# A change to a kernel

A Trainium2 kernel in raw Bass. Each change is traced through the code before it is run; then its result is given, and at the end why.

## The inputs

From the reference program:

~~~python
D_MODEL = 1024
BATCH = 1
SEQ = 256
DEPTH = 2
N_MIXERS = 2
N_A = (DEPTH + 1) // 2
N_B = DEPTH // 2
SSM_EXPAND = 2
D_INNER = SSM_EXPAND * D_MODEL
SSM_HEAD_DIM = 64
SSM_HEADS = D_INNER // SSM_HEAD_DIM
SSM_GROUPS = 8
SSM_HPG = SSM_HEADS // SSM_GROUPS
SSM_STATE = 128
CONV_K = 4
CONV_DIM = D_INNER + 2 * SSM_GROUPS * SSM_STATE
SSM_IN_DIM = D_INNER + CONV_DIM + SSM_HEADS
NORM_GROUP = D_INNER // SSM_GROUPS
CHUNK = 128
DT_MIN = 0.001
DT_MAX = 0.1
MLA_HEADS = 16
Q_LORA = 384
KV_LORA = 256
QK_NOPE = 64
QK_ROPE = 32
V_DIM = 64
QK_DIM = QK_NOPE + QK_ROPE
MLA_IN_DIM = Q_LORA + KV_LORA + QK_ROPE
ROPE_THETA = 10000.0
Q_BLOCK = 128
D_FF = 2816
EPS = 1e-6
DEPTH_2 = 1
CHUNK_2 = 64
MLSTM_HEADS = 4
MLSTM_HD = D_MODEL // MLSTM_HEADS
MLSTM_W = MLSTM_HEADS * MLSTM_HD
DIFF_HEADS = 8
DIFF_HD = D_MODEL // (2 * DIFF_HEADS)
DIFF_W = DIFF_HEADS * 2 * DIFF_HD
RET_HEADS = 4
RET_HD = D_MODEL // RET_HEADS
RET_W = RET_HEADS * RET_HD
N_IN = sum(IN_SIZES)
def setup_inputs(seed=0):
    out = dict(first_inputs(seed))
    for name, value in second_inputs(seed + 1).items():
        if name != "x":
            out[name + "_2"] = value
    return out
def setup_inputs(seed=0):
    import zlib
    import numpy as np
    out = dict(_drawn_inputs(seed))
    spreads = {}
    factors = {'mla_q_a_norm': 6.337,
     'mla_q_norm': 6.525,
     'mla_k_norm': 6.452,
     'diff_lambda_2': 5.429,
     'diff_subln_2': 2.903}
    for name, (base, spread) in spreads.items():
        noise = np.random.default_rng([zlib.crc32(name.encode()), seed]).standard_normal(out[name].shape)
        drawn = base * np.exp(spread * noise) if base else spread * noise
        out[name] = __import__('jax').numpy.asarray(drawn.astype(out[name].dtype))
    for name, factor in factors.items():
        out[name] = (out[name] * factor).astype(out[name].dtype)
    return out
~~~

## The kernel

This version passes the check below. Parts that the changes do not touch are left out, as marked.

~~~python
import math
from contextlib import ExitStack
import numpy as np
import concourse.bass as bass
from concourse import mybir
FP32 = mybir.dt.float32
FP32R = mybir.dt.float32r
I32 = mybir.dt.int32
ALU = mybir.AluOpType
ACT = mybir.ActivationFunctionType
AX = mybir.AxisListType
P = 128
SEQ = 256
NT = SEQ // P
DM = 1024
KD = DM // P
EPS = 1e-6
# ... lines 18 to 20 left out
SLOTS = 3
BLK = 2048
# ... lines 23 to 26 left out
CONV_K = 4
MH, QL, KVL, DN, DR, DV = 16, 384, 256, 64, 32, 64
DQ = DN + DR
HR = DR // 2
# ... lines 31 to 33 left out
LH, LD = 4, 256
LDV = LD + 1
DH, DHD = 8, 64
# ... lines 37 to 44 left out
LINE = 512
# ... lines 46 to 56 left out
class Chain:
    def __init__(self, eng, sem):
        self.eng, self.sem, self.n = eng, sem, 0
    def mark(self, ins):
        ins.then_inc(self.sem, 1)
        self.n += 1
    def wait(self):
        self.eng.wait_ge(self.sem, self.n)
    def link(self, ins):
        self.mark(ins)
        self.wait()
def build(nc, x, positions, norm_w, ffn_w_gate, ffn_w_up, ffn_w_down, ssm_w_in, ssm_conv_w,
# ... lines 69 to 73 left out
    with ctx:
# ... lines 75 to 119 left out
        N = {}
# ... lines 121 to 167 left out
        NB = len(blocks)
        raw = [sb(f"raw{s}", [P, BLK], align=LINE) for s in range(SLOTS)]
        whi = [sb(f"whi{s}", [P, BLK], FP32R, align=LINE) for s in range(SLOTS)]
        wlo = [sb(f"wlo{s}", [P, BLK], FP32R, align=LINE) for s in range(SLOTS)]
        raw_loaded = [sem(f"raw_loaded{s}") for s in range(SLOTS)]
        hi_done, lo_done, block_used = sem("hi_done"), sem("lo_done"), sem("block_used")
        xs_ = sb("x_sb", [P, NT, DM])
        xn = sb("xn", [P, NT, DM])
# ... lines 176 to 198 left out
        PS = ctx.enter_context(nc.psum_tensor("PS", [P, 8, 512], FP32))
        psD = PS[:, 0:4, :]
# ... lines 201 to 205 left out
        pe_own, act_own, dve_own, pool_own = (sem(f"{e}_own") for e in ("pe", "act", "dve", "pool"))
# ... lines 207 to 213 left out
        var = sb("var", [P, NT])
        rstd = sb("rstd", [P, NT])
# ... lines 216 to 220 left out
        F, S_N, S_X = sems("ffn", F_NAMES), sems("norm", N_NAMES), sems("scaled", S_NAMES)
        quarter_done, x_added = sem("quarter_done"), sem("x_added")
        BY_HALF = [(0, 0), (1, 0), (0, 1), (1, 1)]
        BY_TILE = [(0, 0), (0, 1), (1, 0), (1, 1)]
# ... lines 225 to 231 left out
        def load_block(sp, b, n, it=0):
            if n >= SLOTS or not isinstance(it, int):
                sp.wait_ge(lo_done, n + 1 - SLOTS + SLOTS * it)
            for place, src in b.loads:
                sp.dma_start(place(raw[n % SLOTS]), src).then_inc(raw_loaded[n % SLOTS], 16)
        def split_hi(act, n, it=0):
            s, size = n % SLOTS, blocks[n].size
            act.wait_ge(raw_loaded[s], 32 * (n // SLOTS + 1) + 32 * it)
            if n >= SLOTS or not isinstance(it, int):
                act.wait_ge(block_used, n + 1 - SLOTS + SLOTS * it)
            act.activation(whi[s][:, 0:size], raw[s][:, 0:size], ACT.Copy).then_inc(hi_done, 1)
        def split_lo(dve, n, it=0):
            s, size = n % SLOTS, blocks[n].size
            dve.wait_ge(hi_done, n + 1 + SLOTS * it)
            dve.tensor_tensor(wlo[s][:, 0:size], raw[s][:, 0:size], whi[s][:, 0:size].bitcast(FP32),
                              ALU.subtract).then_inc(lo_done, 1)
        def wait_block(pe, n, it=0):
            pe.wait_ge(lo_done, n + 1 + SLOTS * it)
        def wait_high(pe, n, it=0):
            pe.wait_ge(hi_done, n + 1 + SLOTS * it)
# ... lines 252 to 255 left out
        def by_high(pe, o, lh, ll, rh, start):
            pe.matmul(o, lh, rh, start=start, stop=False)
            pe.matmul(o, ll, rh, start=False, stop=False)
        def mul_rows(pe, n, it, k0, nk, width, banks, first, last, Xh=XTh, Xl=XTl, ready=None, part=None):
            s, part = n % SLOTS, part or range(nk)
            wait_high(pe, n, it)
            for k in part:
                if ready is not None:
                    pe.wait_ge(*ready(k0 + k))
                sl = slice(k * width, (k + 1) * width)
                for t in range(NT):
                    ts_ = slice(t * P, (t + 1) * P)
                    by_high(pe, banks[t], Xh[:, k0 + k, ts_], Xl[:, k0 + k, ts_], whi[s][:, sl], first and k == 0)
            wait_block(pe, n, it)
            for k in part:
                sl = slice(k * width, (k + 1) * width)
                for t in range(NT):
                    m = pe.matmul(banks[t], Xh[:, k0 + k, t * P:(t + 1) * P], wlo[s][:, sl], start=False,
                                  stop=last and k == nk - 1)
            if part[-1] == nk - 1:
                m.then_inc(block_used, 1)
            return m
        def mul_out_part(pe, n, lefts, t, k, first, last, bank=lambda t, c: psD[:, 2 * t + c, :], halves=(0, 1)):
            s, (lh, ll) = n % SLOTS, lefts[k]
            for c in halves:
# ... lines 281 to 286 stand in the diff
                for c in range(2):
                    for k in range(2):
                        for t in range(NT):
                            m = mul_out_part(pe, n, lefts, t, k, first, last, bank, (c,))
                    m.then_inc(*((by_half, 1) if c == 0 else (block_used, 1)))
                return m
            s = n % SLOTS
            wait_high(pe, n, it)
            for k in range(2):
                for t in range(NT):
                    for c in range(2):
                        sl = slice(k * DM + c * 512, k * DM + (c + 1) * 512)
                        by_high(pe, bank(t, c), lefts[k][0](t), lefts[k][1](t), whi[s][:, sl], first and k == 0)
            wait_block(pe, n, it)
            for k in range(2):
                for t in range(NT):
                    for c in range(2):
                        sl = slice(k * DM + c * 512, k * DM + (c + 1) * 512)
                        m = pe.matmul(bank(t, c), lefts[k][0](t), wlo[s][:, sl], start=False, stop=last and k == 1)
            m.then_inc(block_used, 1)
            return m
        def last_product(pe, n, lefts, order, norm=None):
            wait_block(pe, n)
            for q, (t, c) in enumerate(order):
# ... lines 311 to 314 left out
                m.then_inc(*((quarter_done, 1) if q < 3 else (block_used, 1)))
# ... lines 316 to 322 left out
        def mul_features(pe, n, bank, it=0):
# ... lines 324 to 332 left out
            m.then_inc(block_used, 1)
# ... lines 334 to 460 left out
        GATE, UP = PS[:, 6:8, :], PS[:, 4:6, :]
# ... lines 462 to 513 left out
        def ffn_dve(dve, i, at, norm):
# ... lines 515 to 524 left out
            def gated(j, ready, free=None, up=UP):
                if free is not None:
                    dve.wait_ge(F["al_done"], free)
                dve.wait_ge(block_used, ready)
                dve.tensor_reduce(out=ff_a[:, :, :], in_=halves_of(up), axis=AX.X, op=ALU.add)\
                   .then_inc(F["up_summed"], 1)
                dve.wait_ge(F["silu_done"], f0 + j + 1)
                dve.wait_ge(F["up_summed"], f0 + j + 1)
                dve.tensor_tensor(flat(ff_a), flat(ff_a), flat(ff_s), ALU.mult).then_inc(F["a_done"], 1)
# ... lines 534 to 557 left out
        def hi_upto(act, at, n):
            while at.n <= min(n, NB - 1):
                split_hi(act, at.n)
                at.n += 1
        def lo_upto(dve, at, n):
            while at.n <= min(n, NB - 1):
                split_lo(dve, at.n)
                at.n += 1
# ... lines 566 to 596 left out
        def norm_act(act, i, col, Xh=XTh):
            S = S_N
# ... lines 599 to 608 left out
        def start_act(act, at):
            S, half = S_N, BLK // 2
# ... lines 611 to 625 left out
        def start_dve(dve, at):
            half = BLK // 2
# ... lines 628 to 638 left out
        def variance(dve, i):
            dve.wait_ge(S_N["sq_done"], NT * (i + 1))
            dve.tensor_scalar(var[:, :], stat[:, :], 1.0 / DM, EPS, ALU.mult, ALU.add).then_inc(S_N["var_done"], 1)
        def rstd_tables(dve, i):
            dve.wait_ge(S_N["rstd_done"], i + 1)
            dve.tensor_scalar(rstd_half[:, :], rstd[:, :], 0.5, None, ALU.mult).then_inc(S_N["half_done"], 1)
# ... lines 645 to 648 left out
        def x_low(dve, i, col, c, Xh=XTh, Xl=XTl):
# ... lines 650 to 654 left out
        def norm_dve(dve, i, col, add, at=None, upto=None, Xh=XTh, Xl=XTl):
            for q in range(3):
                add(q)
            x_low(dve, i, col, 0, Xh, Xl)
            add(3)
            if upto is not None:
                lo_upto(dve, at, upto)
            variance(dve, i)
            if upto is not None:
                rstd_tables(dve, i)
            x_low(dve, i, col, 1, Xh, Xl)
            if upto is None:
                rstd_tables(dve, i)
# ... lines 668 to 684 left out
            for k in range(KD):
                act.wait_ge(S_X["scaled_done"], s0 + k + 1)
                act.activation(XTh[:, k, :], scaled_x(i, k), ACT.Copy).then_inc(S_X["h_done"], 1)
# ... lines 688 to 695 stand in the diff
                        k = 2 * b + c
# ... lines 697 to 721 stand in the diff
        ang = sb("ang", [P, NT, HR])
        turns = sb("turns", [P, NT, HR])
        trig = sb("trig", [P, 2, NT, HR])
# ... lines 725 to 773 left out
        A = sems("ssm", "in xb e dq dt dta dtN coln acc tap silu turned nat z b masked e_done m dx y y_read yz sq var r gs "
# ... lines 775 to 783 left out
        def ssm_pe(pe):
# ... lines 785 to 885 left out
            for g in range(SSM_G):
# ... lines 887 to 889 left out
                left = [(lambda t, k=k: gTh[:, k, t * P:(t + 1) * P], lambda t, k=k: gTl[:, k, t * P:(t + 1) * P])
# ... lines 891 to 895 left out
        def conv_act(act, S, i, n, tiles, taps, bias, prev):
            if n is not None:
# ... lines 898 to 900 left out
                for c in range(2):
                    m = act.activation(conv_acc[:, i % 2, c, :], features(i)[:, c, :], ACT.Identity,
                                       scale=taps(tiles[c], CONV_K - 1), bias=bias(tiles[c]))
# ... lines 904 to 921 left out
        def ssm_act(act, at):
# ... lines 923 to 956 left out
            def high(g):
                act.wait_ge(A["gt"], g + 1)
                for c in range(2):
                    k = 2 * g + c
                    act.activation(gTh[:, k, :], psG[:, g % 2, c * SEQ:(c + 1) * SEQ], ACT.Copy,
                                   scale=cols[0][:, 112 + k:113 + k]).then_inc(A["gh"], 1)
# ... lines 963 to 1150 left out
        def mla_tables_pool(pool, own):
# ... lines 1152 to 1159 left out
            pool.affine_select(out=notyet[:, 2 * P:TRI], in_=notyet[:, 2 * P:TRI], compare_op=ALU.is_ge, fill=-BIG,
                               base=0, pattern=[[-1, P]], channel_multiplier=1).then_inc(M["mask"], 1)
# ... lines 1162 to 1204 left out
        def mla_pe(pe):
# ... lines 1206 to 1215 left out
            def q_part(g, part):
                mul_rows(pe, N[f"q{g}"], 0, 0, 3, 4 * DQ, [Q_BANKS[g][:, t, 0:4 * DQ] for t in range(NT)], True, True,
                         Xh=cTh, Xl=cTl, ready=lambda k: (M["cl"], k + 1), part=part)
            def kv_part(g, part):
                mul_rows(pe, N[f"kv{g}"], 0, 3, 2, 4 * (DN + DV), [KV_BANKS[g][:, t, :] for t in range(NT)], True, True,
                         Xh=cTh, Xl=cTl, ready=lambda k: (M["cl"], k + 1), part=part)
            def turn_heads(kind, g, half, bank):
# ... lines 1223 to 1230 left out
                src = k_of(g) if kind == "k" else q_of(g)
# ... lines 1232 to 1344 left out
        def mla_act(act, at):
# ... lines 1346 to 1377 left out
            def turned(kind, g, half, bank):
# ... lines 1379 to 1381 left out
                act.activation(dst[:, h:h + 2, :], PS[0:DQ, bank, :].rearrange("p (h n) -> p h n", h=2), ACT.Copy,
                               scale=q_gain[:, 0:1] if kind == "q" else 1.0).then_inc(M["tc"], 1)
# ... lines 1384 to 1456 left out
        def mla_dve(dve, at, own):
# ... lines 1458 to 1460 left out
            dve.tensor_scalar(mvar[:, 0, :], mss[:, 0, :], 1.0 / QL, EPS, ALU.mult, ALU.add).then_inc(M["var"], 1)
# ... lines 1462 to 1500 left out
            dve.tensor_scalar(mvar[:, 2, :], mss[:, 2, :], 1.0 / DR, EPS, ALU.mult, ALU.add).then_inc(M["var"], 1)
# ... lines 1502 to 1539 left out
            def out_done(g):
                hs = slice(4 * g, 4 * g + 4)
# ... lines 1542 to 1546 left out
            for h in range(MH + 2):
                if h < MH:
# ... lines 1549 to 1551 left out
                    for t, sl in enumerate((slice(0, P), slice(P, TRI))):
                        m = dve.tensor_tensor_reduce(out=sS[:, h % 2, sl], in0=psG[:, 0, sl], in1=notyet[:, sl],
                                                     scale=1.0, scalar=-3.0e38, op0=ALU.add, op1=ALU.max,
                                                     accum_out=mx[:, h % 2, t:t + 1])
                    own.link(m)
                    dve.tensor_scalar(nmx[:, h % 2, :], mx[:, h % 2, :], -DQ ** -0.5, None, ALU.mult).then_inc(M["nm"], 1)
# ... lines 1558 to 1597 left out
        def mla_pool(pool, own):
            half = neghalf[:, 0:1]
# ... lines 1600 to 1651 left out
        Y = sb("Y", [P, NT, DM], where=b2)
        GT = sb("GT", [P, NT, DM], where=b2)
        HTh = sb("HTh", [P, KD, SEQ], FP32R, where=b2, align=LINE)
        HTl = sb("HTl", [P, KD, SEQ], FP32R, where=b2, align=LINE)
        gain_row = sb("gain_row", [P, DM], where=b2)
# ... lines 1657 to 1671 left out
        zss = sb("zss", [P, NT, 2], where=b2)
        zvar = sb("zvar", [P, NT, 2], where=b2)
# ... lines 1674 to 1677 left out
        with ExitStack() as sub:
# ... lines 1679 to 1681 left out
            AWT = sb("AWT", [P, TRI], where=sub)
            RV = sb("RV", [P, NT, DM], where=sub)
        b2.close()
        later = notyet
# ... lines 1686 to 1696 stand in the diff
                pe.wait_ge(*wait(pair))
            mul_rows(pe, n0 + k, 0, 4 * h, 4, 512, [psD[:, 2 * pair + t, :] for t in range(NT)], h == 0, h == 1)
        def scores_T(pe, h):
# ... lines 1700 to 1725 left out
        def b2_pe(pe):
# ... lines 1727 to 1731 left out
            for i in range(8):
                if i >= 3:
                    pe.wait_ge(B["tap"], max(i - 3, 1))
                if i == 3:
                    pe.wait_ge(B["cp"], 1)
                if i:
                    mul_features(pe, N["mqk"] + i, psD[:, FEATURE_BANK[i % 4], :])
                if i == 7:
                    pe.wait_ge(B["gr"], 1)
# ... lines 1741 to 1747 left out
            mul_rows(pe, N["mv_rest"], 0, 0, 4, 512, [psD[:, b, :] for b in (1, 2)], True, False)
            mul_rows(pe, N["mv_rest"] + 1, 0, 4, 4, 512, [psD[:, b, :] for b in (1, 2)], False, True)
            pe.wait_ge(B["silu"], 8)
            pe.wait_ge(B["gcol"], 1)
            for h in range(LH):
# ... lines 1753 to 1757 left out
                half_chunk(pe, N["mo"], h, lambda q: (B["cp"], 2))
                pe.wait_ge(B["W"], h + 1)
                pe.wait_ge(B["cp"], 2)
                pe.wait_ge(B["vone"], 1)
# ... lines 1762 to 1773 stand in the diff
                if i >= 4:
                    pe.wait_ge(B["fcp"], i - 3)
                mul_pairs(pe, N["dqk"] + i, pair_banks(i))
            def diff_scores(h):
                if h:
                    pe.wait_ge(B["dm"], h)
                for c in range(2):
                    ps = slice(c * DHD, (c + 1) * DHD)
# ... lines 1782 to 1787 stand in the diff
                if c == 0:
                    pe.wait_ge(B["fcp"], 8)
                    diff_scores(0)
            for h in range(DH + 2):
# ... lines 1792 to 1797 stand in the diff
                    pe.wait_ge(B["atc"], g + 1)
                    if g:
                        pe.wait_ge(B["h"], LH + g)
# ... lines 1801 to 1803 left out
                    pe.matmul(psS[:, P:2 * P], AWT[:, 2 * P:TRI], v[:, 1, :], start=False, stop=True).then_inc(B["o"], 1)
                if 1 <= h <= DH:
                    pe.wait_ge(B["aw"], h)
# ... lines 1807 to 1816 stand in the diff
                if i >= 4:
                    pe.wait_ge(B["fcp"], 8 + i - 3)
                mul_pairs(pe, N["rqk"] + i, pair_banks(i))
            for h in range(LH):
# ... lines 1821 to 1823 left out
                scores_T(pe, h).then_inc(B["s"], 1)
                half_chunk(pe, N["rg"], h, lambda q: (B["fcp"], 15 + q))
                pe.wait_ge(B["W"], LH + h + 1)
# ... lines 1827 to 1840 stand in the diff
        def values_act(act, at, n, dst):
            for c in range(2):
                hi_upto(act, at, n + 2 * c + 3)
                act.wait_ge(block_used, n + 2 * c + 2)
                act.activation(dst(c), PS[:, 2 * c:2 * c + 2, :] if dst(c).shape[-1] == 512 else
                               PS[:, 2 * c:2 * c + 2, :].rearrange("p t (h n) -> p t h n", h=2), ACT.Copy)\
                   .then_inc(B["cp"], 1)
        def gate_act(act, at, n, c, func, free):
            hi_upto(act, at, n + 2 * c + 3)
            act.wait_ge(block_used, n + 2 * c + 2)
            if free is not None:
                act.wait_ge(*free)
            act.activation(GT[:, :, c * 512:(c + 1) * 512], PS[:, 2 * c:2 * c + 2, :], func).then_inc(B["gev"], 1)
# ... lines 1854 to 1868 left out
        def features_dve(dve, at, n):
            for i in range(8):
                lo_upto(dve, at, n + i + 2)
                dve.wait_ge(block_used, n + i + 1)
                dve.tensor_reduce(out=QK[:, 2 * i:2 * i + 2, :], in_=pair_banks(i).rearrange("p c (h n) -> p c n h", h=2),
                                  axis=AX.X, op=ALU.add).then_inc(B["fcp"], 1)
        def retention_values(act, c):
            act.wait_ge(block_used, N["rv"] + 4 * c + 2)
            act.activation(RV[:, :, c * 512:(c + 1) * 512], PS[:, 2:4, :], ACT.Copy).then_inc(B["cp"], 1)
        def b2_act(act, at):
# ... lines 1879 to 1883 left out
            act.wait_ge(block_used, N["mv"] + 2)
            for t in range(NT):
                m = act.activation(Vh[:, t, 0:2, 0:LD], psG[:, t, :].rearrange("p (h n) -> p h n", h=2), ACT.Copy,
                                   scale=rstd[:, t:t + 1])
            m.then_inc(B["cp"], 1)
            hi_upto(act, at, N["if"] + 2)
            n = N["mqk"]
            for i in range(9):
                hi_upto(act, at, n + i + 2)
                if i == 1:
                    act.wait_ge(B["x0"], 1)
                    act.activation(grow[:, G_E, :], grow[:, G_Q, :], ACT.Exp, scale=-1.0).then_inc(B["e"], 1)
# ... lines 1896 to 1898 left out
                if i == 6:
                    act.wait_ge(B["gr"], 1)
                    act.activation(grow[:, G_LN, :], grow[:, G_Q, :], ACT.Exp, scale=-1.0).then_inc(B["e"], 1)
                    act.wait_ge(B["lam"], 1)
                    act.activation(lsum[:, :], lsum[:, :], ACT.Exp).then_inc(B["lam"], 1)
                conv_act(act, B, i, (n + i if i else N["mqk0"]) if i < 8 else None, (2 * i, 2 * i + 1), b2_taps,
                         lambda ct: 0.0, QK[:, 2 * (i - 1):2 * i, :] if i else None)
            hi_upto(act, at, N["mv_rest"] + 3)
            act.wait_ge(block_used, N["mv_rest"] + 2)
            act.activation(Vh[:, :, 2:4, 0:LD], PS[:, 1:3, :].rearrange("p t (h n) -> p t h n", h=2), ACT.Copy)\
               .then_inc(B["cp"], 1)
            for h in range(LH):
                hi_upto(act, at, N["mo"] + h + 2)
                act.wait_ge(B["seg"], h + 1)
                act.activation(gate_w[:, :], gate_w[:, :], ACT.Exp, scale=-1.0).then_inc(B["w"], 1)
# ... lines 1914 to 1922 stand in the diff
            for h in range(DH + 1):
                hi_upto(act, at, filled(h))
                if h < DH:
                    act.wait_ge(B["nm"], h + 1)
                    for t, sl in enumerate((slice(0, P), slice(P, TRI))):
                        for c in range(2):
                            act.activation(U[:, h % 2, c, sl], U[:, h % 2, c, sl], ACT.Exp, scale=DHD ** -0.5,
                                           bias=dnm[:, h % 2, t, c:c + 1],
                                           accum_out=dsum[:, h % 2, t, c:c + 1]).then_inc(B["de"], 1)
                if h in (2, 8):
                    c = h // 8
                    act.wait_ge(block_used, N["gd"] + 4 * c + 2)
                    act.wait_ge(B["yv"], 1)
                    act.activation(GT[:, :, c * 512:(c + 1) * 512], PS[:, 0:2, :], ACT.Sigmoid).then_inc(B["gev"], 1)
                if h == 5:
                    retention_values(act, 0)
                if h >= 1:
                    g = h - 1
                    act.wait_ge(B["at"], g + 1)
                    if g:
                        act.wait_ge(B["o"], LH + g)
# ... lines 1944 to 1952 stand in the diff
                act.activation(rdec[:, h, :], gate_w[:, :], ACT.Exp,
                               scale=math.log(1.0 - 2.0 ** (-5.0 - h))).then_inc(B["rtab"], 1)
            features_act(act, at, N["rqk"])
            for h in range(LH):
                hi_upto(act, at, N["rg"] + h + 2)
# ... lines 1958 to 1968 stand in the diff
            for q, (t, c) in enumerate(BY_TILE):
# ... lines 1970 to 1991 stand in the diff
                sl = slice(h * 512, (h + 1) * 512)
                dve.scalar_tensor_tensor(out=xs_[:, t, sl], in0=xn[:, t, sl], scalar=post_rstd[:, t:t + 1],
                                         in1=xs_[:, t, sl], op0=ALU.mult, op1=ALU.add).then_inc(x_added, 1)
            return add
        def post_pool(pool, i):
            for t in range(NT):
                pool.wait_ge(B["zvar"], NT * i + t + 1)
                pool.tensor_tensor(post_rstd[:, t:t + 1], var[:, t:t + 1], neghalf[:, 0:1], ALU.pow).then_inc(B["zr"], 1)
        def head_variance_dve(dve, i, width):
            dve.wait_ge(B["sq"], NT * (i + 1))
            dve.tensor_scalar(ovar[:, i, :], oss[:, i, :], 1.0 / width, EPS, ALU.mult, ALU.add).then_inc(B["var"], 1)
        def head_norm_dve(dve, own, i, width, eps_scale=None):
            if eps_scale is None:
                head_variance_dve(dve, i, width)
            else:
# ... lines 2007 to 2009 left out
                dve.tensor_scalar(ovar[:, i, :], ovar[:, i, :], 1.0 / width, EPS, ALU.mult, ALU.add).then_inc(B["var"], 1)
            dve.wait_ge(B["r"], i + 1)
        def gate_out_dve(dve, first):
            for c in range(2):
                dve.wait_ge(B["gev"], first + c)
                dve.tensor_tensor(xn[:, :, c * 512:(c + 1) * 512], xn[:, :, c * 512:(c + 1) * 512],
                                  GT[:, :, c * 512:(c + 1) * 512], ALU.mult).then_inc(B["hs"], 1)
        def b2_dve(dve, at, own):
# ... lines 2018 to 2023 left out
            def lambda_input():
# ... lines 2025 to 2028 left out
                dve.tensor_reduce(out=lsum[:, :], in_=ff_a[:, 0, 0:2 * DHD].rearrange("p (k n) -> p k n", k=2), axis=AX.X,
                                  op=ALU.add).then_inc(B["lam"], 1)
                own.link(dve.tensor_scalar(sub_row[:, :], sub_row[:, :], 1.0 - LAM_INIT, None, ALU.mult))
            def gate_input():
                dve.wait_ge(block_used, N["if"] + 1)
# ... lines 2034 to 2051 left out
            def gate_sums():
# ... lines 2053 to 2057 left out
                dve.tensor_tensor(grow[:, G_Q, :], grow[:, G_B, :], grow[:, G_CM, :], ALU.add).then_inc(B["gr"], 1)
# ... lines 2059 to 2075 left out
            for h in range(LH + 1):
# ... lines 2077 to 2086 left out
                if h:
# ... lines 2088 to 2096 left out
                    for t in range(NT):
                        m = dve.tensor_scalar(xn[:, t, g * LD:(g + 1) * LD], PS[:, 6 + t, 0:LD], den[:, 2, t:t + 1], None,
                                              ALU.mult)
                    m.then_inc(B["h"], 1)
                if h < LH:
                    dve.wait_ge(B["w"], h + 1)
                    if h:
                        dve.wait_ge(B["o"], h)
                    dve.scalar_tensor_tensor(out=W[:, :], in0=psG[:, 0, 0:TRI], scalar=LD ** -0.5, in1=gate_w[:, :],
                                             op0=ALU.mult, op1=ALU.mult).then_inc(B["W"], 1)
# ... lines 2107 to 2113 stand in the diff
            dve.wait_ge(B["gev"], 4)
            dve.tensor_tensor(Y[:, :, :].rearrange("p t n -> p (t n)"), flatD, GT[:, :, :].rearrange("p t n -> p (t n)"),
                              ALU.mult).then_inc(B["yv"], 1)
            dve.wait_ge(B["dtab"], 2)
# ... lines 2118 to 2121 left out
            dve.wait_ge(B["lam"], 2)
# ... lines 2123 to 2125 left out
            lo_upto(dve, at, N["dv"] + 5)
            for h in range(DH + 3):
                if h < DH:
                    slope = 2.0 ** (-8.0 * (h + 1.0) / DH)
                    dve.wait_ge(B["ssq"], h + 1)
                    if h >= 2:
                        dve.wait_ge(B["aw"], h - 1)
# ... lines 2133 to 2136 left out
                    dve.tensor_reduce(out=dmx[:, h % 2, 0, :], in_=U[:, h % 2, :, 0:P], axis=AX.X, op=ALU.max)\
                       .then_inc(B["dm"], 1)
                    own.link(dve.tensor_reduce(out=dmx[:, h % 2, 1, :], in_=U[:, h % 2, :, P:TRI], axis=AX.X, op=ALU.max))
                    dve.wait_ge(B["dm"], h + 1)
                    dve.tensor_scalar(dnm[:, h % 2, :, :], dmx[:, h % 2, :, :], -DHD ** -0.5, None, ALU.mult)\
                       .then_inc(B["nm"], 1)
                if h >= 3:
                    head_variance_dve(dve, LH + h - 3, P)
                if 1 <= h <= DH:
                    g, u = h - 1, (h - 1) % 2
                    dve.wait_ge(B["de"], 4 * g + 4)
                    own.mark(dve.reciprocal(dinv[:, g % 4, :], dsum[:, u, :, 0]))
# ... lines 2149 to 2153 left out
                    for t, sl in enumerate((slice(0, P), slice(P, TRI))):
                        m = dve.scalar_tensor_tensor(out=AW[:, sl], in0=U[:, u, 1, sl], scalar=dmix[:, t:t + 1],
                                                     in1=U[:, u, 0, sl], op0=ALU.mult, op1=ALU.add)
                    m.then_inc(B["aw"], 1)
                if h >= 3:
                    g = h - 3
                    dve.wait_ge(B["r"], LH + g + 1)
                    own.link(dve.tensor_tensor(ors[:, LH + g, :], ors[:, LH + g, :], dinv[:, g % 4, :], ALU.mult))
                    for t in range(NT):
                        m = dve.scalar_tensor_tensor(out=xn[:, t, g * P:(g + 1) * P], in0=psS[:, t * P:(t + 1) * P],
                                                     scalar=ors[:, LH + g, t:t + 1], in1=sub_row[:, :],
# ... lines 2165 to 2171 stand in the diff
            lo_upto(dve, at, N["rg"] + 1)
            dve.wait_ge(B["rtab"], LH + 1)
            own.link(dve.scalar_tensor_tensor(out=rdec[:, :, :], in0=rdec[:, :, :], scalar=LD ** -0.5,
                                              in1=causal[:, :].unsqueeze(1).to_broadcast([P, LH, TRI]),
                                              op0=ALU.mult, op1=ALU.mult))
            for h in range(LH + 1):
                if h < LH:
                    dve.wait_ge(B["s"], LH + h + 1)
                    if h:
                        dve.wait_ge(B["o"], LH + DH + h)
                    dve.tensor_tensor(W[:, :], psG[:, 0, 0:TRI], rdec[:, h, :], ALU.mult).then_inc(B["W"], 1)
                if h:
                    g = h - 1
                    head_norm_dve(dve, own, LH + DH + g, LD)
                    for t in range(NT):
                        m = dve.tensor_scalar(xn[:, t, g * LD:(g + 1) * LD], PS[:, 6 + t, 0:LD],
                                              ors[:, LH + DH + g, t:t + 1], None, ALU.mult)
                    m.then_inc(B["h"], 1)
# ... lines 2190 to 2207 stand in the diff
            dve.wait_ge(B["gev"], gev)
            own.link(dve.tensor_tensor(GT[:, :, :].rearrange("p t n -> p (t n)"), flatD,
                                       GT[:, :, :].rearrange("p t n -> p (t n)"), ALU.mult))
            dve.tensor_tensor(Y[:, :, :], Y[:, :, :], GT[:, :, :], ALU.add).then_inc(B["yv"], 1)
        def b2_pool(pool, own):
            for h in range(LH):
                pool.wait_ge(B["var"], h + 1)
                pool.tensor_tensor(ors[:, h, :], ovar[:, h, :], neghalf[:, 0:NT], ALU.pow).then_inc(B["r"], 1)
            pool.wait_ge(B["o"], LH)
            pool.iota(dist[:, 0:P], [[-1, P]], base=0, channel_multiplier=1, allow_small_or_imprecise_dtypes=True)\
                .then_inc(B["dtab"], 1)
            pool.iota(dist[:, P:TRI], [[-1, SEQ]], base=P, channel_multiplier=1, allow_small_or_imprecise_dtypes=True)\
                .then_inc(B["dtab"], 1)
            for g in range(DH):
                i = LH + g
                pool.wait_ge(B["var"], i + 1)
                pool.tensor_tensor(ors[:, i, :], ovar[:, i, :], neghalf[:, 0:NT], ALU.pow).then_inc(B["r"], 1)
            pool.wait_ge(B["h"], LH + DH)
# ... lines 2226 to 2229 left out
            pool.tensor_scalar(gate_w[:, :], gate_w[:, :], 0.0, None, ALU.max).then_inc(B["rtab"], 1)
            for h in range(LH):
                i = LH + DH + h
                pool.wait_ge(B["var"], i + 1)
# ... lines 2234 to 2237 left out
        def _(sp):
# ... lines 2239 to 2253 left out
            def first_block(k, nk, done):
                v = ffn_w_gate[0, 0].rearrange("(c p) n -> p c n", p=P)
                sp.dma_start(raw[0][:, k * FCH:(k + nk) * FCH].rearrange("p (k n) -> p k n", n=FCH),
                             v[:, k:k + nk, 0:FCH]).then_inc(done, 16)
# ... lines 2258 to 2263 left out
            for src, r, at in NROW[1:]:
                sp.dma_start(rows[r][at:at + src.shape[0], :], src).then_inc(s_rows, 16)
# ... lines 2266 to 2303 left out
        def _(pool):
# ... lines 2305 to 2310 left out
            pool.affine_select(out=ident[:, :], in_=ident[:, :], compare_op=ALU.not_equal, fill=1.0,
                               base=0, pattern=[[-1, P]], channel_multiplier=1).then_inc(s_const, 1)
# ... lines 2313 to 2354 left out
        def _(dve):
# ... lines 2356 to 2368 left out
            norm_dve(dve, 1, 8, add_ffn(dve, 1, 0), at, N["z"] + 1, X1h, X1l)
            ssm_dve(dve, at, own)
            norm_dve(dve, 2, 16, adds(dve, 2, BY_HALF, N["ssm_out"] + 8, lambda t: 1.0))
            ffn_dve(dve, 1, at, 2)
            norm_dve(dve, 3, 24, add_ffn(dve, 3, 1))
            ffn_dve(dve, 2, at, 3)
            norm_dve(dve, 4, 32, add_ffn(dve, 4, 2), at, N["cq"] + 1)
            mla_dve(dve, at, own)
            norm_dve(dve, 5, 40, adds(dve, 5, BY_HALF, N["mla_out"] + 4, lambda t: 1.0))
# ... lines 2378 to 2386 stand in the diff
        def _(pe):
            own = Chain(pe, pe_own)
            pe.wait_ge(s_const, 4)
# ... lines 2390 to 2418 left out
~~~

## The check

Each version is built for the chip and then run in the instruction-level simulator with its race detector on. The run must end, and the outputs must be finite and agree with the reference within bounds. A version can fail by a data race, a semaphore race, a deadlock, NaN or inf, wrong values, a read of memory that it has not written, or a refusal by the build. The simulator fills memory that was never written with NaN and refuses most reads of bytes that still belong to an earlier tile. The race detector takes semaphore waits and drains, with what follows from them, as order. Queue order serves between TensorE's matmuls and transposes, except in the row-tile case below; on another engine it does not order a compute instruction's write after an earlier compute instruction's read, whatever the distance. It also counts as data races, when nothing orders them, two engines on one PSUM bank and 32-partition quadrant, reads included; two matmuls from different row tiles of one tiling mode into one bank and quadrant; and two Pool instructions in which different Q7 cores both read or both write the same 16 partitions, the cores being counted from each operand's start partition. A wait on an engine's compute instruction covers its earlier compute instructions. Most reads of SBUF or PSUM bytes last written under another tensor's name are refused, padding included.

## Change 1, to the kernel above

~~~diff
--- before.py
+++ after.py
@@ -281,6 +281,22 @@
                 sl = slice(k * DM + c * 512, k * DM + (c + 1) * 512)
                 m = mm3(pe, bank(t, c), lh(t), ll(t), whi[s][:, sl], wlo[s][:, sl], first and k == 0, last and k == 1)
             return m
+        def mul_out_held(pe, n, lefts, cells, hold):
+            s = n % SLOTS
+            wait_high(pe, n)
+            for part in (cells[0:2], cells[2:4]):
+                if part == cells[2:4]:
+                    pe.wait_ge(*hold)
+                for k in range(2):
+                    for t, c in part:
+                        sl = slice(k * DM + c * 512, k * DM + (c + 1) * 512)
+                        by_high(pe, psD[:, 2 * t + c, :], lefts[k][0](t), lefts[k][1](t), whi[s][:, sl], k == 0)
+            wait_block(pe, n)
+            for k in range(2):
+                for t, c in cells:
+                    sl = slice(k * DM + c * 512, k * DM + (c + 1) * 512)
+                    m = pe.matmul(psD[:, 2 * t + c, :], lefts[k][0](t), wlo[s][:, sl], start=False, stop=False)
+            m.then_inc(block_used, 1)
         def mul_out(pe, n, it, lefts, first, last, bank=lambda t, c: psD[:, 2 * t + c, :], by_half=None):
             if by_half:
                 wait_block(pe, n, it)
@@ -688,8 +704,8 @@
         def norm_pool(pool, i):
             pool.wait_ge(S_N["var_done"], i + 1)
             pool.tensor_tensor(rstd[:, :], var[:, :], neghalf[:, 0:NT], ALU.pow).then_inc(S_N["rstd_done"], 1)
-        def left_pe(pe, S, src, ready):
-            for b in range(4):
+        def left_pe(pe, S, src, ready, blocks_of=range(4)):
+            for b in blocks_of:
                 pe.wait_ge(*ready(b))
                 for c in range(2):
                     for t in range(NT):
@@ -697,25 +713,29 @@
                         m = pe.transpose(flatG[:, (2 * k + t) * P:(2 * k + t + 1) * P], src[:, t, k * P:(k + 1) * P],
                                          ident[:, :])
                 m.then_inc(S["lt"], 1)
-        def left_act(act, S, Xh, base=0):
-            for b in range(4):
+        def left_act(act, S, Xh, base=0, blocks_of=range(4)):
+            for b in blocks_of:
                 act.wait_ge(S["lt"], base + b + 1)
                 act.activation(Xh[:, 2 * b:2 * b + 2, :], PS[:, 4 + b, :].rearrange("p (k n) -> p k n", k=2), ACT.Copy)\
                    .then_inc(S["lh"], 1)
-        def left_dve(dve, S, Xh, Xl, base=0):
-            for b in range(4):
+        def left_dve(dve, S, Xh, Xl, base=0, blocks_of=range(4)):
+            for b in blocks_of:
                 dve.wait_ge(S["lh"], base + b + 1)
                 dve.tensor_tensor(Xl[:, 2 * b:2 * b + 2, :], PS[:, 4 + b, :].rearrange("p (k n) -> p k n", k=2),
                                   Xh[:, 2 * b:2 * b + 2, :].bitcast(FP32), ALU.subtract).then_inc(S["ll"], 1)
-        def project_pe(pe, S, n, Xh, Xl, base=0, by_tile=None, by_half=None):
+        def project_pe(pe, S, n, Xh, Xl, base, cells, hold, turn_rest=None, by_tile=None, by_half=None):
             for b in range(4):
                 pe.wait_ge(S["ll"], base + b + 1)
                 left = [(lambda t, k=k: Xh[:, k, t * P:(t + 1) * P], lambda t, k=k: Xl[:, k, t * P:(t + 1) * P])
                         for k in (2 * b, 2 * b + 1)]
-                if by_tile and b == 3:
+                if b == 0:
+                    mul_out_held(pe, n, left, cells, hold)
+                    if turn_rest is not None:
+                        turn_rest()
+                elif by_tile and b == 3:
                     last_product(pe, n + b, left, by_tile)
                 else:
-                    mul_out(pe, n + b, 0, left, b == 0, b == 3, by_half=by_half if b == 3 else None)
+                    mul_out(pe, n + b, 0, left, False, b == 3, by_half=by_half if b == 3 else None)
         posi = sb("posi", [P, NT], I32)
         posf = sb("posf", [P, NT])
         freq = sb("freq", [P, HR])
@@ -1686,11 +1706,19 @@
         grow = Y[0:LH, :, :].rearrange("p t (r n) -> p (t r) n", n=SEQ)
         G_F, G_E, G_LN, G_D, G_Q, G_I, G_B, G_CM = range(8)
         B = sems("b2", "in x0 e gr gcolt gcol acc tap silu cp gev vone hs yv fcp s seg w W o sq var r h "
-                       "lt lh ll dm nm de aw at atc ssq lam dtab rtab zsq zvar zr half")
+                       "lt lh ll dm nm de aw at atc ssq lam dtab rtab zsq zvar zr half y1")
         def chunk(pe, n, pair):
             banks = [psD[:, 2 * pair + t, :] for t in range(NT)]
             mul_rows(pe, n, 0, 0, 4, 512, banks, True, False)
             mul_rows(pe, n + 1, 0, 4, 4, 512, banks, False, True)
+        def gate_chunks(pe, n, gev, turns):
+            for k in range(4):
+                if k % 2 == 0:
+                    pe.wait_ge(B["gev"], gev + k // 2)
+                if k == 3:
+                    turns()
+                mul_rows(pe, n + k, 0, 4 * (k % 2), 4, 512, [psD[:, 2 * (k // 2) + t, :] for t in range(NT)],
+                         k % 2 == 0, k % 2 == 1)
         def half_chunk(pe, n0, k, wait):
             pair, h = k // 2, k % 2
             if h == 0:
@@ -1762,12 +1790,8 @@
                 if h:
                     pe.wait_ge(B["h"], h)
                 values_T(pe, h, LDV).then_inc(B["o"], 1)
-            for c in range(2):
-                pe.wait_ge(B["gev"], 1 + c)
-                chunk(pe, N["gm"] + 2 * c, c)
-            left_pe(pe, B, xn, lambda b: (B["hs"], b // 2 + 1))
-            pe.wait_ge(B["gev"], 4)
-            project_pe(pe, B, N["mlstm_out"], HTh, HTl)
+            gate_chunks(pe, N["gm"], 1, lambda: left_pe(pe, B, xn, lambda b: (B["hs"], b // 2 + 1)))
+            project_pe(pe, B, N["mlstm_out"], HTh, HTl, 0, BY_TILE, (B["gev"], 4))
             for i in range(8):
                 if i == 2:
                     pe.wait_ge(B["yv"], 1)
@@ -1782,6 +1806,8 @@
                     pe.matmul(psG[:, c, 0:P], QK[ps, h, 0:P], QK[ps, KD + h, 0:P], start=True, stop=True)
                     m = pe.matmul(psG[:, c, P:TRI], QK[ps, h, P:SEQ], QK[ps, KD + h, :], start=True, stop=True)
                 m.then_inc(B["ssq"], 1)
+            def turn_heads_of(of):
+                left_pe(pe, B, xn, lambda b: (B["h"], LH + 2 * b + 2), of)
             for c in range(2):
                 pe.wait_ge(B["fcp"], 7 + c)
                 chunk(pe, N["dv"] + 2 * c, c)
@@ -1792,6 +1818,9 @@
                 if h < DH:
                     if h:
                         diff_scores(h)
+                if h == DH + 1:
+                    pe.wait_ge(B["dm"], DH)
+                    turn_heads_of(range(2))
                 fill_steps(pe, h)
                 if h >= 2:
                     g = h - 2
@@ -1807,10 +1836,9 @@
                     for c in range(3):
                         m = pe.transpose(psT[:, c * P:(c + 1) * P], AW[:, c * P:(c + 1) * P], ident[:, :])
                     m.then_inc(B["at"], 1)
-            left_pe(pe, B, xn, lambda b: (B["h"], LH + 2 * b + 2))
+            turn_heads_of(range(2, 3))
             pe.wait_ge(B["gev"], 6)
-            pe.wait_ge(B["cp"], 6)
-            project_pe(pe, B, N["diff_out"], HTh, HTl, 4)
+            project_pe(pe, B, N["diff_out"], HTh, HTl, 4, BY_TILE, (B["cp"], 6), lambda: turn_heads_of(range(3, 4)))
             for i in range(8):
                 if i == 2:
                     pe.wait_ge(B["yv"], 2)
@@ -1827,14 +1855,12 @@
                 if h:
                     pe.wait_ge(B["h"], LH + DH + h)
                 values_T(pe, h, LD, RV).then_inc(B["o"], 1)
-            for c in range(2):
-                pe.wait_ge(B["gev"], 7 + c)
-                chunk(pe, N["gr"] + 2 * c, c)
-            left_pe(pe, B, xn, lambda b: (B["hs"], 2 + b // 2 + 1))
-            pe.wait_ge(B["gev"], 10)
-            project_pe(pe, B, N["ret_out"], HTh, HTl, 8, by_half=B["half"])
-            left_pe(pe, B, Y, lambda b: (B["yv"], 3 + b // 2))
-            project_pe(pe, B, N["y_out"], HTh, HTl, 12, by_tile=BY_TILE)
+            gate_chunks(pe, N["gr"], 7, lambda: left_pe(pe, B, xn, lambda b: (B["hs"], 2 + b // 2 + 1)))
+            project_pe(pe, B, N["ret_out"], HTh, HTl, 8, BY_TILE, (B["gev"], 10), by_half=B["half"])
+            def turn_y(of):
+                left_pe(pe, B, Y, lambda b: (B["yv"], 3 + b), of)
+            turn_y(range(2))
+            project_pe(pe, B, N["y_out"], HTh, HTl, 12, BY_HALF, (B["y1"], 1), lambda: turn_y(range(2, 4)), by_tile=BY_TILE)
             turn_x(pe, 7, 0)
         def b2_taps(ct, j):
             return cols[2][:, j * 2 * KD + ct:j * 2 * KD + ct + 1]
@@ -1914,9 +1940,10 @@
                 squares_act(act, h, LD, [PS[:, 6, 0:LD], PS[:, 7, 0:LD]])
                 if h % 2:
                     gate_act(act, at, N["mo"], h // 2, ACT.Sigmoid, None)
-            for c in range(2):
-                gate_act(act, at, N["gm"], c, ACT.Sigmoid, (B["hs"], c + 1))
+            gate_act(act, at, N["gm"], 0, ACT.Sigmoid, (B["hs"], 1))
+            hi_upto(act, at, N["mlstm_out"])
             left_act(act, B, HTh)
+            gate_act(act, at, N["gm"], 1, ACT.Sigmoid, (B["hs"], 2))
             hi_upto(act, at, N["mlstm_out"] + 4)
             features_act(act, at, N["dqk"])
             values_act(act, at, N["dv"], lambda c: V[:, :, c * 512:(c + 1) * 512])
@@ -1944,9 +1971,13 @@
                     act.activation(AWT[:, :], psT[:, 0:TRI], ACT.Copy).then_inc(B["atc"], 1)
                 if h >= 2:
                     diff_squares(act, h - 2)
+            left_act(act, B, HTh, 4, range(2))
+            hi_upto(act, at, N["diff_out"] + 1)
+            retention_values(act, 1)
             diff_squares(act, DH - 1)
-            retention_values(act, 1)
-            left_act(act, B, HTh, 4)
+            left_act(act, B, HTh, 4, range(2, 3))
+            hi_upto(act, at, N["diff_out"] + 2)
+            left_act(act, B, HTh, 4, range(3, 4))
             hi_upto(act, at, N["diff_out"] + 4)
             for h in range(LH):
                 act.wait_ge(B["rtab"], 1)
@@ -1958,11 +1989,14 @@
                 squares_act(act, LH + DH + h, LD, [PS[:, 6, 0:LD], PS[:, 7, 0:LD]])
                 if h % 2:
                     gate_act(act, at, N["rg"], h // 2, ACT.Silu, (B["yv"], 2))
-            for c in range(2):
-                gate_act(act, at, N["gr"], c, ACT.Sigmoid, (B["hs"], 2 + c + 1))
+            gate_act(act, at, N["gr"], 0, ACT.Sigmoid, (B["hs"], 3))
+            hi_upto(act, at, N["ret_out"])
             left_act(act, B, HTh, 8)
+            gate_act(act, at, N["gr"], 1, ACT.Sigmoid, (B["hs"], 4))
             hi_upto(act, at, N["ret_out"] + 4)
-            left_act(act, B, HTh, 12)
+            left_act(act, B, HTh, 12, range(2))
+            hi_upto(act, at, N["y_out"] + 2)
+            left_act(act, B, HTh, 12, range(2, 4))
             hi_upto(act, at, N["y_out"] + 5)
             post_act(act, 7, N["y_out"] + 4)
         def post_act(act, i, used, scale=lambda t: 1.0):
@@ -1970,22 +2004,28 @@
                 act.wait_ge(*((quarter_done, 3 * (i - 1) + q + 1) if q < 3 else (block_used, used)))
                 act.activation(Y[:, t, c * 512:(c + 1) * 512], psD[:, 2 * t + c, :], ACT.Square, scale=scale(t),
                                accum_out=zss[:, t, c:c + 1]).then_inc(B["zsq"], 1)
-        def post_dve(dve, own, i, gain_ready, scale=None):
+        def post_dve(dve, own, i, gain_ready, used, scale=None):
+            def gained(q):
+                t, c = BY_TILE[q]
+                dve.wait_ge(*((quarter_done, 3 * (i + 6) + q + 1) if q < 3 else (block_used, used)))
+                return dve.tensor_tensor(xn[:, t, c * 512:(c + 1) * 512], psD[:, 2 * t + c, :],
+                                         gain_row[:, c * 512:(c + 1) * 512], ALU.mult)
+            def variance_of(t):
+                dve.wait_ge(B["zsq"], 4 * i + 2 * t + 2)
+                own.link(dve.tensor_scalar(zvar[:, t, :], zss[:, t, :], 1.0 / DM, EPS / 2, ALU.mult, ALU.add))
+                dve.tensor_tensor(var[:, t:t + 1], zvar[:, t, 0:1], zvar[:, t, 1:2], ALU.add).then_inc(B["zvar"], 1)
             def add(q):
                 t, h = BY_TILE[q]
+                if q == 0:
+                    dve.wait_ge(*gain_ready)
+                    own.mark(gained(0))
+                    variance_of(0)
+                    own.mark(gained(1))
+                    own.link(gained(2))
+                if q == 2:
+                    variance_of(1)
+                    own.link(gained(3))
                 if h == 0:
-                    dve.wait_ge(*gain_ready)
-                    for c in range(2):
-                        dve.wait_ge(B["zsq"], 4 * i + 2 * t + c + 1)
-                        own.mark(dve.tensor_scalar(zvar[:, t, c:c + 1], zss[:, t, c:c + 1], 1.0 / DM, EPS / 2,
-                                                   ALU.mult, ALU.add))
-                        if c:
-                            own.wait()
-                            dve.tensor_tensor(var[:, t:t + 1], zvar[:, t, 0:1], zvar[:, t, 1:2], ALU.add)\
-                               .then_inc(B["zvar"], 1)
-                        m = dve.tensor_tensor(xn[:, t, c * 512:(c + 1) * 512], psD[:, 2 * t + c, :],
-                                              gain_row[:, c * 512:(c + 1) * 512], ALU.mult)
-                    own.link(m)
                     dve.wait_ge(B["zr"], NT * i + t + 1)
                     if scale is not None:
                         own.link(dve.tensor_tensor(post_rstd[:, t:t + 1], post_rstd[:, t:t + 1], scale(t), ALU.mult))
@@ -2107,7 +2147,7 @@
                     lo_upto(dve, at, N["mo"] + h + 2)
             dve.wait_ge(B["h"], LH)
             gate_out_dve(dve, 1)
-            lo_upto(dve, at, N["mlstm_out"] + 1)
+            lo_upto(dve, at, N["mlstm_out"])
             left_dve(dve, B, HTh, HTl)
             lo_upto(dve, at, N["mlstm_out"] + 4)
             dve.wait_ge(block_used, N["mlstm_out"] + 4)
@@ -2165,7 +2205,12 @@
                                                      op0=ALU.mult, op1=ALU.mult)
                     m.then_inc(B["h"], 1)
                 lo_upto(dve, at, filled(h))
-            left_dve(dve, B, HTh, HTl, 4)
+                if h == DH + 1:
+                    left_dve(dve, B, HTh, HTl, 4, range(2))
+                    lo_upto(dve, at, N["diff_out"] + 1)
+            left_dve(dve, B, HTh, HTl, 4, range(2, 3))
+            lo_upto(dve, at, N["diff_out"] + 2)
+            left_dve(dve, B, HTh, HTl, 4, range(3, 4))
             lo_upto(dve, at, N["diff_out"] + 4)
             add_gated(dve, own, N["diff_out"] + 4, 6)
             features_dve(dve, at, N["rqk"])
@@ -2190,18 +2235,31 @@
                 lo_upto(dve, at, N["rg"] + h + 2)
             dve.wait_ge(B["h"], 2 * LH + DH)
             gate_out_dve(dve, 7)
-            lo_upto(dve, at, N["ret_out"] + 1)
+            lo_upto(dve, at, N["ret_out"])
             left_dve(dve, B, HTh, HTl, 8)
             lo_upto(dve, at, N["ret_out"] + 4)
             dve.wait_ge(B["gev"], 10)
-            for c, done in enumerate(((B["half"], 1), (block_used, N["ret_out"] + 4))):
-                dve.wait_ge(*done)
-                sl = slice(c * 512, (c + 1) * 512)
+            def gated(c, lo, hi):
+                sl = slice(c * 512 + lo, c * 512 + hi)
                 for t in range(NT):
-                    m = dve.tensor_tensor(GT[:, t, sl], psD[:, 2 * t + c, :], GT[:, t, sl], ALU.mult)
-                own.link(m)
+                    m = dve.tensor_tensor(GT[:, t, sl], psD[:, 2 * t + c, lo:hi], GT[:, t, sl], ALU.mult)
+                return m
+            def y_sum(b):
+                sl = slice(b * 256, (b + 1) * 256)
                 dve.tensor_tensor(Y[:, :, sl], Y[:, :, sl], GT[:, :, sl], ALU.add).then_inc(B["yv"], 1)
-            left_dve(dve, B, HTh, HTl, 12)
+            dve.wait_ge(B["half"], 1)
+            for b in range(2):
+                own.link(gated(0, b * 256, (b + 1) * 256))
+                y_sum(b)
+            left_dve(dve, B, HTh, HTl, 12, range(1))
+            dve.wait_ge(block_used, N["ret_out"] + 4)
+            gated(1, 0, 512).then_inc(B["y1"], 1)
+            dve.wait_ge(B["y1"], 1)
+            y_sum(2)
+            y_sum(3)
+            left_dve(dve, B, HTh, HTl, 12, range(1, 2))
+            lo_upto(dve, at, N["y_out"] + 2)
+            left_dve(dve, B, HTh, HTl, 12, range(2, 4))
             lo_upto(dve, at, N["y_out"] + 4)
         def add_gated(dve, own, used, gev):
             dve.wait_ge(block_used, used)
@@ -2378,9 +2436,9 @@
             ffn_dve(dve, 3, at, 5)
             norm_dve(dve, 6, 48, add_ffn(dve, 6, 3), at, N["mv"] + 1, HTh, HTl)
             b2_dve(dve, at, own)
-            norm_dve(dve, 7, 64, post_dve(dve, own, 0, (B["in"], 80)))
+            norm_dve(dve, 7, 64, post_dve(dve, own, 0, (B["in"], 80), N["y_out"] + 4))
             ffn_dve(dve, 4, at, 7)
-            post = post_dve(dve, own, 1, (B["in"], 96), lambda t: rstd[:, t:t + 1])
+            post = post_dve(dve, own, 1, (B["in"], 96), NB, lambda t: rstd[:, t:t + 1])
             for q in range(4):
                 post(q)
         @block.tensor
~~~

### Trace

1. The hunks, in order.
- `mul_out_held`: first block of a projection; cells[0:2], then a wait on `hold`, then cells[2:4]; psD banks 0-3, `hi_done`, `lo_done`, `block_used`.
- `left_pe`, `left_act`, `left_dve` gain `blocks_of`; banks 4-7, `lt`, `lh`, `ll`.
- `project_pe`: block 0 goes through `mul_out_held`, then `turn_rest`.
- New semaphore `y1`; new `gate_chunks` puts the turns before the last gate block.
- PE mLSTM, diff and retention tails reordered; the waits `gev` 4, `cp` 6, `gev` 10 move into `hold`; Y turns wait `yv` 3+b.
- ACT tails: `left_act` moves before gate half 1; diff and y `left_act` are split.
- `post_dve`: new `gained(q)` reads `psD[:, 2*t+c, :]` on `quarter_done`/`block_used`; new `variance_of(t)`; new argument `used`.
- DVE tails: `lo_upto` limits, split `left_dve`, `gated`/`y_sum`, `y1`.
- Callers pass `N["y_out"] + 4` and `NB`.

2. `post_dve`, who reads each psD bank and what orders the reads. ACT in `post_act`: `act.wait_ge(*((quarter_done, 3 * (i - 1) + q + 1) if q < 3 else (block_used, used)))`, then a Square of `psD[:, 2 * t + c, :]` with `.then_inc(B["zsq"], 1)`. For `post_act(act, 7, ...)` the values are 19, 20, 21, then `block_used` at `N["y_out"] + 4`. DVE in `gained(q)` with i = 0: `3 * (0 + 6) + q + 1` = 19, 20, 21, then the same `block_used` value. The counts agree, so both engines are ordered after PE's write of each quarter.

3. Are the two readers ordered against each other? The removed block held `dve.wait_ge(B["zsq"], 4 * i + 2 * t + c + 1)` ahead of each DVE read of bank 2t+c, so each DVE read followed ACT's read of that bank. The new sequence on DVE for i = 0:
- `gained(0)`: bank 0, waits `gain_ready` and `quarter_done` 19. No `zsq` wait comes before it. ACT's q = 0 Square reads bank 0 on the same value 19.
- `variance_of(0)`: waits `zsq` 2, which covers ACT's reads of banks 0 and 1.
- `gained(1)`: bank 1, covered by `zsq` 2.
- `gained(2)`: bank 2, waits `quarter_done` 21 only; ACT's read of bank 2 raises `zsq` to 3, which DVE has not waited on.
- `variance_of(1)`: `zsq` 4, so `gained(3)` on bank 3 is covered.

Could another chain order bank 0? `gain_ready` is `(B["in"], 80)`, a load count, and says nothing of ACT's Squares. DVE's last waits on ACT before this are `lh` up to 16 and `hi_done` through `lo_upto(dve, at, N["y_out"] + 4)`; all those ACT instructions precede `post_act`. In the other direction, ACT's loop waits only on PE counts, and `gained(0)` increments only `dve_own`. PE's quarter 19 cannot depend on `gained(0)`, which waits for it. So ACT and DVE read bank 0, all 128 partitions, released by the same increment and with no order. The check counts two engines on one bank and quadrant as a data race, reads included, and the Trainium skill, PSUM — Partial Sum Buffer, states that a ScalarE read against a VectorE read of one bank and quadrant raises the collision error. Bank 2 repeats it, and so does i = 1 (values 22 and 24).

4. Is this point reached, or does an earlier part stop? mLSTM tail, n = `N["gm"]`, with `N["mlstm_out"]` = n+4 taken from the old code's block order (the table is left out). PE runs blocks n..n+2, then turns, then n+3. ACT's gate 0 does `hi_upto(n + 3)`, needing `block_used` n+1, then waits n+2. `hi_upto(N["mlstm_out"])` splits n+4 and needs `block_used` n+2, met. `left_act` needs `lt`, which needs `hs` 1 and 2 from `gate_out_dve(dve, 1)`, needing `gev` 1 and 2 only. DVE's `lo_upto(N["mlstm_out"])` needs `hi_done` n+5, given before `left_act`; the old +1 would have needed block n+3 used, and is lowered. Gate 1 waits `block_used` n+4, given by k = 3 with `lo_done` n+4 available. No cycle forms.

5. Held banks. With BY_TILE, cells[0:2] are banks 0 and 1, cells[2:4] banks 2 and 3. Gate 0 reads `PS[:, 0:2, :]` (`gev` 3), gate 1 reads `PS[:, 2:4, :]` (`gev` 4, the hold). PE no longer waits `gev` 3 directly before writing banks 0 and 1. It waits `ll` 1, which follows `lh` 1, an ACT instruction after gate 0; a wait on an engine's compute instruction covers its earlier compute instructions, so that closes it. Retention has the same shape with `gev` 9 and 10. In the diff tail banks 0-1 are freed by `gev` 6 and banks 2-3 by `cp` 6 from `retention_values(act, 1)`. Each bank gets `start` at `k == 0` once and `stop` in block 3.

6. Diff tail. At h = 9 PE waits `dm` 8 and turns b = 0, 1 into banks 4 and 5, waiting `h` 6 and 8. DVE raises `h` to LH+g+1 at trip g+3, so 8 arrives at trip 6. Bank 4-5 score reads by DVE precede `dm` 8. Which banks `psS` and `psT` occupy is left out. ACT's `hi_upto(N["diff_out"] + 1)` needs `block_used` at diff_out−1, which depends on `fill_steps` and `filled`, also left out. DVE at trip 9 does `left_dve` range(2), needing `lh` 5, 6, which ACT gives before `diff_squares(act, DH - 1)`; trip 10 then takes that square. Turn b = 2 waits `h` 10 (trip 8), b = 3 waits `h` 12 (trip 10). After `lo_upto(diff_out + 1)` at trip 9 PE has the low parts of blocks 0 and 1. ACT's `hi_upto(diff_out + 2)` needs `block_used` diff_out, raised before block 0. The printed waits close without a cycle.

7. Y tail. `yv` stands at 2 after `add_gated`; four `y_sum` calls give 3..6, matching `3 + b`. `y_sum(b)` covers columns 256b..256b+255, and turn b reads k = 2b, 2b+1, the same columns. BY_HALF cells[0:2] are banks 0 and 2, read by `gated(0, ...)` before `ll` 13; banks 1 and 3 are read by `gated(1, 0, 512)` and held by `y1`. `left_act(..., 12, range(2))` overwrites HTh blocks 0-1 after `lt` 13, a PE instruction behind all ret_out matmuls. `y_sum(2)` reads GT after `dve.wait_ge(B["y1"], 1)`. PE's turn 1 waits `yv` 4, given before DVE's `lh` 13 wait. Block y_out's low part was split by `lo_upto(ret_out + 4)`. `y1` has one increment, so its waits are unambiguous.

8. Remaining points in `post_dve`. `variance_of` takes `zvar[:, t, :]`, shape [P, 2], linked before the add. `gained` has one PSUM input and one SBUF input, legal on DVE. `gained(0)` writes `xn` columns after PE's turns of `xn`, which precede quarter 19. `add(0)` reads `xn` after `own.link(gained(2))`. These hold.

9. Weighing. The reordered tails show no cycle or miscount in the printed lines, with some diff-tail lines left out. The removed `zsq` wait leaves ACT's Square and DVE's `gained(0)` on bank 0 unordered on every schedule, and again on bank 2. The forecast is a PSUM bank conflict reported as a data race at the first `post_dve`, just after the y_out projection's first quarter.

Verdict before the run: it fails with a data race (chance of passing: 4 in 100).

### Result

The version failed with a data race.

~~~text
PsumBankConflict: PSUM bank conflict (core 0): Activation READ(PS) and the earlier DVE READ(PS) both use PSUM bank 0, partitions 0-31, and nothing orders them: the earlier instruction is DVE instruction #1270 and engine Activation is only synchronized with DVE instructions through #1268.
Prior Instruction I-4651 : DVE TensorTensor wait:S[quarter_done]>=19 out=[dt.float32@xn_set:[[2048, 128], [1, 512]]] in=[dt.float32@PS_set:[[4096, 128], [1, 512]], dt.float32@gain_row_set:[[1024, 128], [1, 512]]] op=AluOpType.mult  update:S[dve_own]++1
Current Instruction I-2617 : ACT Activation wait:S[quarter_done]>=19 out=[dt.float32@Y_set:[[2048, 128], [1, 512]], dt.float32@zss_set:[[4, 128], [1, 1]]] in=[dt.float32@PS_set:[[4096, 128], [1, 512]], 0, 1, 0] func=ActivationFunctionType.Square  update:S[b2_zsq]++1
~~~

## Trying a fix

Step 3 found this. The message's DVE #1270 (I-4651) is `gained(0)`, and ACT's I-2617 is the q = 0 Square; both wait on `quarter_done` 19. The repair restores the dropped `zsq` wait inside `gained`, which also covers bank 2 and i = 1.

~~~diff
--- before.py
+++ after.py
@@ -2009,4 +2009,5 @@
                 t, c = BY_TILE[q]
                 dve.wait_ge(*((quarter_done, 3 * (i + 6) + q + 1) if q < 3 else (block_used, used)))
+                dve.wait_ge(B["zsq"], 4 * i + q + 1)
                 return dve.tensor_tensor(xn[:, t, c * 512:(c + 1) * 512], psD[:, 2 * t + c, :],
                                          gain_row[:, c * 512:(c + 1) * 512], ALU.mult)
~~~

Each `gained(q)` now waits for `zsq` at 4 * i + q + 1, raised by ACT's Square of the same bank, so every pair of reads is ordered for both values of i. The Squares wait only for PE counts, so no cycle arises. The remaining risk is a second fault in the reordered tails, above all the diff tail, whose `psS` and `psT` banks are left out. Chance of passing: 80 in 100.

The patched version passed the check.

The run confirms that the `zsq` wait inside `gained` closes the reported conflict, and that nothing behind it fails; the patched version was not run on a chip. The patch cures the fault. It gives up only the overlap of the two reads of one bank, which was the fault, and keeps the new place of the multiplies. The `quarter_done`/`block_used` wait beside it is now redundant, since the Square waits for the same count.

## Why change 1 failed

The rule is the check's: two engines on one PSUM bank and quadrant must be ordered, reads included. In the passing kernel the same multiply stood behind `dve.wait_ge(B["zsq"], 4 * i + 2 * t + c + 1)`.

A chip would be harmed when the reads overlap (not run): the Trainium skill, PSUM — Partial Sum Buffer, states that such a pair of reads raises the collision error and mostly returns wrong data.

The trace in hindsight. Step 3 decided it and holds. One slip stands in step 4: the old `lo_upto(dve, at, N["mlstm_out"] + 1)` would have needed `block_used` n+3, which block n+2 raises before the turns, and not block n+3 used. The verdict does not rest on it. The further places that step 3 names, `gained(2)` on bank 2 and the same reads for i = 1, were not reached by the failing run; in the patched version `gained(2)` waits `zsq` 4i + 3. Steps 4, 6 and 7 rested on left-out lines (the block table, `fill_steps`, `filled`, the banks of `psS` and `psT`). The patched version keeps those tails unchanged and passed, which settles them for the simulator only.

To carry over. When a PSUM read is moved from a wait on another reader's semaphore to a wait on the matmul's own semaphore, list every other engine that reads or writes that bank and quadrant and is no longer ordered against the moved read. Two readers of one PSUM bank and quadrant on different engines need an order between them, not only after the writer.
